# A change to a kernel

A Trainium2 kernel in Tile. Each change is traced through the code before it is run; then its result is given, and at the end why.

## The inputs

From the reference program:

~~~python
D_MODEL = 1024
BATCH = 1
SEQ = 1024
DEPTH = 1
GRID_W = 64
CTX_LEN = 256
N_HEADS = 8
HEAD_DIM = 64
ATTN_W = N_HEADS * HEAD_DIM
WIN_ROWS_MAX = 8
WIN_COLS = 16
FOURIER_GROUPS = 4
FOURIER_GROUP_DIM = 64
FOURIER_W = FOURIER_GROUPS * FOURIER_GROUP_DIM
CONV_W = 256
CONV_K = 31
N_BRANCHES = 3
NORM_EPS = 1e-6
IN_SIZES = (ATTN_W,) * 4 + (FOURIER_W,) * 2 + (CONV_W,) * 3 + (D_MODEL,) * N_BRANCHES
IN_W = sum(IN_SIZES)
kernel_name = 'hybrid_natten_fourier_conformer_prefix_block'
_drawn_inputs = setup_inputs
def setup_inputs(seed: int = 0) -> dict:
    key = jax.random.key(seed)
    ks = jax.random.split(key, 20)
    def nrm(k, shape, s):
        return jax.random.normal(k, shape, jnp.float32) * s
    return {
        'x': nrm(ks[0], (BATCH, SEQ, D_MODEL), 1.0),
        'c': nrm(ks[1], (BATCH, D_MODEL), 1.0),
        'ctx': nrm(ks[2], (BATCH, CTX_LEN, D_MODEL), 1.0),
        'c_ctx': nrm(ks[3], (D_MODEL,), 1.0),
        'w_mod': nrm(ks[4], (DEPTH, D_MODEL, 3 * D_MODEL), 0.5 * D_MODEL ** -0.5),
        'b_mod': nrm(ks[5], (DEPTH, 3 * D_MODEL), 0.01),
        'g_pre': 1.0 + nrm(ks[6], (DEPTH, D_MODEL), 0.02),
        'g_post': 1.0 + nrm(ks[7], (DEPTH, D_MODEL), 0.02),
        'w_in': nrm(ks[8], (DEPTH, D_MODEL, IN_W), D_MODEL ** -0.5),
        'rpb': nrm(ks[9], (DEPTH, N_HEADS, 2 * WIN_ROWS_MAX - 1, 2 * WIN_COLS - 1), 0.5),
        'w_four': nrm(ks[10], (DEPTH, FOURIER_W, FOURIER_W), FOURIER_W ** -0.5),
        'conv_dw': nrm(ks[11], (DEPTH, CONV_K, CONV_W), CONV_K ** -0.5),
        'conv_db': nrm(ks[12], (DEPTH, CONV_W), 0.01),
        'conv_ln_g': 1.0 + nrm(ks[13], (DEPTH, CONV_W), 0.02),
        'conv_ln_b': nrm(ks[14], (DEPTH, CONV_W), 0.01),
        'w_pw': nrm(ks[15], (DEPTH, CONV_W, CONV_W), CONV_W ** -0.5),
        'p_attn': nrm(ks[16], (DEPTH, ATTN_W, D_MODEL), ATTN_W ** -0.5),
        'p_four': nrm(ks[17], (DEPTH, FOURIER_W, D_MODEL), FOURIER_W ** -0.5),
        'p_conv': nrm(ks[18], (DEPTH, CONV_W, D_MODEL), CONV_W ** -0.5),
        'w_out': nrm(ks[19], (DEPTH, D_MODEL, D_MODEL), D_MODEL ** -0.5),
    }
def setup_inputs(seed=0):
    import zlib
    import numpy as np
    out = dict(_drawn_inputs(seed))
    spreads = {}
    factors = {'b_mod': 5.172,
     'g_pre': 6.523,
     'g_post': 25.982,
     'rpb': 5.323,
     'conv_db': 50.985,
     'conv_ln_g': 39.654,
     'conv_ln_b': 64.0}
    for name, (base, spread) in spreads.items():
        noise = np.random.default_rng([zlib.crc32(name.encode()), seed]).standard_normal(out[name].shape)
        drawn = base * np.exp(spread * noise) if base else spread * noise
        out[name] = jnp.asarray(drawn.astype(out[name].dtype))
    for name, factor in factors.items():
        out[name] = (out[name] * factor).astype(out[name].dtype)
    return out
~~~

## The kernel

This version passes the check below. Parts that the changes do not touch are left out, as marked.

~~~python
import math
from contextlib import ExitStack
import numpy as np
import concourse.bass as bass
import concourse.tile as tile
from concourse import mybir
from concourse._compat import with_exitstack
from concourse.masks import make_identity
F32 = mybir.dt.float32
F32R = mybir.dt.float32r
BF16 = mybir.dt.bfloat16
AF = mybir.ActivationFunctionType
ALU = mybir.AluOpType
PSUM = bass.MemoryType.PSUM
DRAM = bass.MemoryType.DRAM
P = 128
D = 1024
T = 1024
TC = 256
KT = D // P
EPS = 1e-6
NEG = -1.0e30
GW = 64
ROWS = T // GW
CONV_K = 31
PADL = CONV_K // 2
RPB_R0 = 5
RPB_ROWS = 26
RPB_PITCH = 32
Q0, K0, V0, GA0, UF0, GF0, CA0, CB0, GC0, SA0, SF0, SC0 = (
    0, 512, 1024, 1536, 2048, 2304, 2560, 2816, 3072, 3328, 4352, 5376,
)
COL_BSH, COL_BSC, COL_GPRE, COL_C, COL_DB, COL_LG, COL_LB, COL_DW = 0, 8, 16, 24, 32, 34, 36, 38
NCOL = COL_DW + 2 * CONV_K
def dap(ap, offset, dims):
    return bass.AP(tensor=ap.tensor, offset=ap.offset + offset, ap=dims)
def f32(ap):
    return ap.bitcast(F32)
@with_exitstack
def block_kernel(ctx: ExitStack, tc: tile.TileContext, x, ctxt, cvec, cctx, wmodt, wgate,
                 rows2, cols, w_in, rpbp, w_four, w_pw, pst, w_out, masks, bdc, bds, dcos, dsin, out):
    nc = tc.nc
    pe, act, dve, pool, sp = nc.tensor, nc.scalar, nc.vector, nc.gpsimd, nc.sync
    def after(later, earlier):
        tc.add_manual_dep(later.ins, earlier.ins.name,
                          mybir.DependencyInfo(mybir.DependencyClass.NoSync, mybir.DependencyReason.DATA),
                          reason="issue order")
    def pools(stack, **kw):
        return stack.enter_context(tc.tile_pool(reuse_waits="tile", **kw))
    dpool = ctx.enter_context(tc.tile_pool(name="dpool", bufs=1, space=DRAM))
    vd = dpool.tile([T + TC, D], F32, name="vd")
    fcd = dpool.tile([8, P, T], F32, name="fcd")
    thd = dpool.tile([16, P, T], F32, name="thd")
    rsd = dpool.tile([1, T], F32, name="rsd")
    cst = ctx.enter_context(tc.tile_pool(name="cst", bufs=1))
    wp = ctx.enter_context(tc.tile_pool(name="wp", bufs=2))
    hstack = ctx.enter_context(ExitStack())
    hp = pools(hstack, name="hp", bufs=1)
    colt = cst.tile([P, NCOL], F32, name="colt")
    sp.dma_start(colt, cols)
    ident = cst.tile([P, P], F32, name="ident")
    make_identity(nc, ident)
    mhalf = cst.tile([P, 1], F32, name="mhalf")
    pool.memset(mhalf, -0.5)
    ones = cst.tile([P, P], F32, name="ones")
    pool.memset(ones, 1.0)
    hb = cst.tile([P, 4], F32, name="hb")
    dve.tensor_scalar(out=hb, in0=colt[:, COL_LG:COL_LG + 4], scalar1=0.5, scalar2=None, op0=ALU.mult)
    hh = [hp.tile([P, T], F32R, tag=f"hh{k}", name=f"hh{k}") for k in range(KT)]
    hl = [hp.tile([P, T], F32R, tag=f"hl{k}", name=f"hl{k}") for k in range(KT)]
    def split(src, hi, lo, lo_eng=None):
        return act.copy(hi, src), (lo_eng or pool).tensor_tensor(out=lo, in0=src, in1=f32(hi), op=ALU.subtract)
    wq = []
    held = []
    state = {"raw": 0, "spl": 0}
    def wreq(ap, k, n, parts=1, lo=None):
        wq.append([ap, k, n, None, None, None, parts, lo])
        return len(wq) - 1
    def emit_raw(i):
        while state["raw"] <= min(i, len(wq) - 1):
            e = wq[state["raw"]]
            t = wp.tile([P, e[1], e[2]], F32, tag="raw", bufs=2, name=f"raw{state['raw']}")
            sp.dma_start(t, e[0])
            e[3] = t
            state["raw"] += 1
    def emit_split(i):
        while state["spl"] <= min(i, len(wq) - 1):
            j = state["spl"]
            emit_raw(j)
            e = wq[j]
            if e[6] == 0:
                state["spl"] += 1
                continue
            e[4] = wp.tile([P, e[1], e[2]], F32R, tag="whi", name=f"whi{j}")
            e[5] = wp.tile([P, e[1], e[2]], F32R, tag="wlo", name=f"wlo{j}")
            for i in range(e[6]):
                ks = slice(i * e[1] // e[6], (i + 1) * e[1] // e[6])
                ops = split(e[3][:, ks], e[4][:, ks], e[5][:, ks], e[7] or state.get("lo"))
                for op, prev in zip(ops, held):
                    after(op, prev)
            state["spl"] += 1
    def wget(i):
        emit_split(i)
        emit_raw(i + 1)
        emit_split(i + 1)
        emit_raw(i + 2)
        return wq[i][4], wq[i][5]
    def wcol(c0, parts=1):
        return wreq(w_in[:, c0:c0 + P].rearrange("(k p) c -> p k c", p=P), KT, P, parts)
    def mm3(ps, wh, wl, mh, ml, start, stop, **kw):
        pe.matmul(ps, wh, mh, start=start, stop=False, **kw)
        pe.matmul(ps, wh, ml, start=False, stop=False, **kw)
        pe.matmul(ps, wl, mh, start=False, stop=stop, **kw)
    def tokens_half(pm, wh, wl, half):
        ps = pm.tile([P, 512], F32, tag="m", name="ps")
        s = slice(half * 512, half * 512 + 512)
        for k in range(KT):
            mm3(ps, wh[:, k], wl[:, k], hh[k][:, s], hl[k][:, s], k == 0, k == KT - 1)
            if k % 2 == 1 and k < KT - 1:
                yield None
        yield ps
    def run(gen):
        ps = None
        for v in gen:
            if v is not None:
                ps = v
        return ps
    def wv(ch, kk):
        return wreq(w_in[kk * 512:(kk + 1) * 512, V0 + ch * 256:V0 + ch * 256 + 256]
                    .rearrange("(k p) c -> p k c", p=P), 4, 256, 2)
    def wdft(m, ch):
        return wreq(m[:, ch * 256:(ch + 1) * 256].rearrange("(k p) c -> p k c", p=P), 4, 256, 2)
    i_s = [[0, 0, 0] for _ in range(8)]
    i_v, i_kc, i_dft = [[0, 0], [0, 0]], [0] * 4, [[0, 0], [0, 0]]
    i_uf = [wcol(UF0 + c * P, 4) for c in range(2)]
    i_cb1 = wcol(CB0 + P)
    for n in range(2):
        for i in range(2):
            i_v[n][i] = wv(n, i)
            i_kc[2 * n + i] = wcol(K0 + (2 * n + i) * P)
    for n in range(4):
        i_dft[n // 2][n % 2] = wdft((dcos, dsin)[n % 2], n // 2)
        if n < 3:
            i_s[n][1] = wcol(SF0 + n * P, 2)
    i_gf = [wcol(GF0 + c * P, 2) for c in range(2)]
    i_k, i_q, i_ga = [0] * 4, [0] * 4, [0] * 4
    i_k[0], i_q[0] = wcol(K0), wcol(Q0)
    i_s[3][1] = wcol(SF0 + 3 * P)
    i_gc = [wcol(GC0 + c * P) for c in range(2)]
    i_k[1] = wcol(K0 + P)
    i_p = [0] * 8
    plan = [["s0", "s1", "q1", "s2"], ["k2", "g0", "q2", "s3"], ["k3", "g1", "q3", "s4"],
            ["g2", "s5", "g3", "s6"]]
    for what in sum(plan, []) + ["s7"]:
        n = int(what[1])
        if what[0] == "k":
            i_k[n] = wcol(K0 + n * P)
        elif what[0] == "q":
            i_q[n] = wcol(Q0 + n * P)
        elif what[0] == "g":
            i_ga[n] = wcol(GA0 + n * P)
        else:
            i_s[n][2] = wcol(SC0 + n * P)
    pairs = []
    i_f = [wcol(SF0 + d * P) for d in (4, 5)]
    for b, d in [(1, 6)] + [(0, d) for d in range(0, 8, 2)]:
        pairs.append((b, d, [wcol((SA0, SF0)[b] + (d + i) * P, 0) for i in range(2)]))
    for d in range(8):
        i_p[d] = wreq(pst[:, d * P:(d + 1) * P].rearrange("(k p) c -> p k c", p=P), KT, P)
    i_o1 = [wreq(w_out[kk * 256:(kk + 1) * 256, 0:512].rearrange("(k p) c -> p k c", p=P), 2, 512)
            for kk in range(4)]
    st = ExitStack()
    stm = ExitStack()
    p0 = pools(stm, name="p0", bufs=1)
    pz = pools(stm, name="pz", bufs=2)
    pst0 = pools(st, name="pst0", bufs=2, space=PSUM)
    ps0 = pools(st, name="ps0", bufs=1, space=PSUM)
    sman = ExitStack()
    sman.enter_context(tc.manual_schedule(engines={
        mybir.EngineType.PE, mybir.EngineType.Activation, mybir.EngineType.DVE, mybir.EngineType.Pool,
        mybir.EngineType.SP}))
    H = (slice(0, 512), slice(512, 1024))
    def wide(tag, name):
        return wp.tile([P, KT, P], F32, tag=tag, name=name).rearrange("p k c -> p (k c)")
    def row_load(src, tag):
        r = wide("wlo", f"sr_{tag}")[0:1]
        sp.dma_start(r, src)
        return r, p0.tile([P, D], F32, name=f"sb_{tag}")
    def row_act(b, h, ps):
        act.activation(b[:, H[h]], ps, AF.Tanh, scale=0.5)
    def row_end(b, h, ps):
        dve.scalar_tensor_tensor(out=b[:, H[h]], in0=b[:, H[h]], scalar=1.0, in1=ps, op0=ALU.add, op1=ALU.mult)
    def row_half(r, b, h):
        ps = pst0.tile([P, 512], F32, tag="tp", name="ps")
        pe.matmul(ps, ones[0:1, :], r[:, H[h]], start=True, stop=True)
        row_act(b, h, ps)
        row_end(b, h, ps)
    wts = {}
    def load_mod(kt):
        wts[kt] = []
        for s in range(2):
            if kt < 5:
                t = pz.tile([P, D], F32, tag="wmod", name="wt", bufs=NB)
            else:
                t = p0.tile([P, D], F32, tag=f"x{2 * (kt - 5) + s}", name="wt")
            sp.dma_start(t, wmodt[s * D + kt * P:s * D + (kt + 1) * P, :])
            wts[kt].append(t)
    def modulation(kt, row, av, sv, which=(0, 1)):
        m = pz.tile([P, 1], F32, tag="mm", name="m")
        for s in which:
            jk = pz.tile([P, D], F32, tag="junk", name="jk", bufs=1)
            dve.tensor_tensor_reduce(out=jk, in0=wts[kt][s], in1=row, scale=0.5,
                                     scalar=colt[:, 8 * s + kt:8 * s + kt + 1],
                                     op0=ALU.mult, op1=ALU.add, accum_out=m if s else sv[:, kt:kt + 1])
        if 1 in which:
            dve.scalar_tensor_tensor(out=av[:, kt:kt + 1], in0=m, scalar=1.0,
                                     in1=colt[:, COL_GPRE + kt:COL_GPRE + kt + 1], op0=ALU.add, op1=ALU.mult)
    def norm_load(src, i, pl):
        xt = pl.tile([P, D], F32, tag=f"x{i}", name=f"x{i}")
        sp.dma_start(xt, src[i * P:(i + 1) * P, :])
        return xt
    def norm_scale(xt, pl, jp, jtag, eng=None):
        jk = jp.tile([P, D], F32, tag=jtag, name="sq", bufs=1)
        ms = pl.tile([P, 1], F32, tag="ms", name="ms", bufs=3)
        if eng is dve:
            dve.tensor_tensor_reduce(out=jk, in0=xt, in1=xt, scale=1.0 / D, scalar=EPS, op0=ALU.mult,
                                     op1=ALU.add, accum_out=ms)
        else:
            ss = pl.tile([P, 1], F32, tag="ss", name="ss", bufs=3)
            act.activation(jk, xt, AF.Square, accum_out=ss)
            dve.tensor_scalar(out=ms, in0=ss, scalar1=1.0 / D, scalar2=EPS, op0=ALU.mult, op1=ALU.add)
        rs = pl.tile([P, 1], F32, tag="rs", name="rs", bufs=3)
        pool.tensor_tensor(out=rs, in0=ms, in1=mhalf, op=ALU.pow)
        return lambda: dve.tensor_scalar(out=xt, in0=xt, scalar1=rs, scalar2=None, op0=ALU.mult)
    av = cst.tile([P, KT], F32, name="av")
    sv = cst.tile([P, KT], F32, name="sv")
    avc = cst.tile([P, KT], F32, name="avc")
    svc = cst.tile([P, KT], F32, name="svc")
    NB, XK = 11, (4, 5, 6)
    w0 = {}
    c_ps = [[ps0.tile([P, 512], F32, name=f"c{c}_{h}") for h in range(2)] for c in range(3)]
    def w0_load(k):
        w0[k] = [pz.tile([P, 384], F32, tag="w0r", name="wr", bufs=3)]
        sp.dma_start(w0[k][0], w_in[k * P:(k + 1) * P, CA0:CA0 + 384])
    def w0_split(k):
        w0[k] += [pz.tile([P, 384], F32R, tag=f"w0{x}", name=f"w0{x}", bufs=3) for x in "hl"]
        split(*w0[k])
    xT = {}
    def turn(k, h):
        tp = pst0.tile([P, 512], F32, tag="tp", name="tp")
        for i in range(4):
            pe.transpose(tp[:, i * P:(i + 1) * P], xts[h * 4 + i][:, k * P:(k + 1) * P], ident)
        if h == 0:
            if k < 6:
                xT[k] = wide(("raw", "whi", "wlo")[k // 2], f"xT{k}")
            elif k == 6:
                xT[k] = p0.tile([P, D], F32, tag="sq", name="xT6", bufs=1)
            else:
                xT[k] = pz.tile([P, D], F32, tag="wmod", name="xT7", bufs=NB)
        act.copy(xT[k][:, H[h]], tp)
    h32s = {}
    def h_mod(k, h, eng):
        t = h32s[k, h] = pz.tile([P, 512], F32, tag="h32", name="h32", bufs=3)
        src = xT[k][:, H[h]]
        if eng is act:
            act.activation(t, src, AF.Identity, scale=av[:, k:k + 1], bias=sv[:, k:k + 1])
        else:
            dve.tensor_scalar(out=t, in0=src, scalar1=av[:, k:k + 1], scalar2=sv[:, k:k + 1],
                              op0=ALU.mult, op1=ALU.add)
    def h_split(k, h, eng=None):
        split(h32s.pop((k, h)), hh[k][:, H[h]], hl[k][:, H[h]], eng)
    def h_part(k, h, eng=None, meng=act):
        h_mod(k, h, meng)
        h_split(k, h, eng)
    def c_part(k, h):
        _, wh, wl = w0[k]
        for lo in range(2):
            for c in range(3):
                cs = slice(c * P, (c + 1) * P)
                if lo:
                    pe.matmul(c_ps[c][h], wh[:, cs], hl[k][:, H[h]], start=False, stop=k == KT - 1)
                else:
                    pe.matmul(c_ps[c][h], wh[:, cs], hh[k][:, H[h]], start=k == 0, stop=False)
                    pe.matmul(c_ps[c][h], wl[:, cs], hh[k][:, H[h]], start=False, stop=False)
# ... lines 285 to 294 left out
    def scales(i, eng=None):
        return norm_scale(xts[i], p0, p0 if eng is None else pz, "sq" if eng is None else "junk", eng)
# ... lines 297 to 389 left out
    u = [cv.tile([P, T + CONV_K - 1], F32, name=f"u{c}") for c in range(2)]
    cacc = [cva.tile([P, T], F32, name=f"cacc{c}") for c in range(2)]
# ... lines 392 to 394 left out
    def glu(c, h, ca, cb):
        th = gt.tile([P, 512], F32, tag="gth", name="th")
        act.activation(th, cb, AF.Tanh, scale=0.5)
        s = slice(PADL + h * 512, PADL + h * 512 + 512)
        dve.scalar_tensor_tensor(out=u[c][:, s], in0=th, scalar=1.0, in1=ca, op0=ALU.add, op1=ALU.mult)
    dwt = colt[:, COL_DW:COL_DW + 2 * CONV_K]
    dve.tensor_scalar(out=dwt, in0=dwt, scalar1=0.5, scalar2=None, op0=ALU.mult)
    def conv_gen(c):
        for k in range(CONV_K):
            w = dwt[:, c * CONV_K + k:c * CONV_K + k + 1]
            if k == 0:
                dve.tensor_scalar(out=cacc[c], in0=u[c][:, 0:T], scalar1=w,
                                  scalar2=colt[:, COL_DB + c:COL_DB + c + 1], op0=ALU.mult, op1=ALU.add)
            else:
                tc.keep_in_program_order(dve.scalar_tensor_tensor(
                    out=cacc[c], in0=u[c][:, k:k + T], scalar=w, in1=cacc[c], op0=ALU.mult, op1=ALU.add))
            yield
    for h in range(2):
        glu(0, h, c_ps[0][h], c_ps[2][h])
    ca1 = [cv.tile([P, 512], F32, name=f"ca1{h}") for h in range(2)]
# ... lines 415 to 417 left out
    def conv_all():
        for c in range(2):
            yield from conv_gen(c)
    conv = conv_all()
    def taps(n):
        for _ in range(n):
            next(conv, None)
# ... lines 425 to 428 left out
    kctx = [kcp.tile([P, 2, TC], F32R, name=f"kctx{p}") for p in range(4)]
    bx = ExitStack()
    hcp = pools(bx, name="hcp", bufs=1)
    ch_ = [hcp.tile([P, TC], F32R, name=f"ch{k}") for k in range(KT)]
    cl_ = [hcp.tile([P, TC], F32R, name=f"cl{k}") for k in range(KT)]
    yf = [hcp.tile([P, T], F32, name=f"yf{m}") for m in range(2)]
    fa = pools(bx, name="fa", bufs=1)
    uts = [fa.tile([P, T], F32, tag=f"fold{c}", name=f"ut{c}") for c in range(2)]
# ... lines 437 to 441 left out
    def defer(n, f):
        if now[0] is None:
            f()
        else:
            later.append((now[0] + n, f))
    def put_k(dst, ps, s):
        for h_, (a, b) in enumerate(((0, 64), (64, 0))):
            act.activation(dst[a:a + 64, h_, s], ps[a:a + 64], AF.Copy, scale=0.125)
            def low(h_=h_, a=a, b=b):
                dve.scalar_tensor_tensor(out=dst[b:b + 64, h_, s], in0=ps[a:a + 64], scalar=0.125,
                                         in1=f32(dst[a:a + 64, h_, s]), op0=ALU.mult, op1=ALU.subtract)
            defer(1, low)
    def gate_tile(wi, pmx, tmp, pre, post):
        wh, wl = wget(wi)
        for h in range(2):
            for ps in tokens_half(pmx, wh, wl, h):
                if ps is None:
                    yield
            th = tmp.tile([P, 512], F32, tag="gth", name="th")
            act.activation(th, ps, AF.Tanh, scale=0.5)
            s = slice(h * 512, h * 512 + 512)
            def gate(th=th, ps=ps, s=s):
                dve.scalar_tensor_tensor(out=th, in0=th, scalar=1.0, in1=ps, op0=ALU.add, op1=ALU.mult)
                pool.tensor_tensor(out=post(s), in0=pre(s), in1=th, op=ALU.mult)
            defer(1, gate)
            yield
    def col_tile(wi, use):
        wh, wl = wget(wi)
        for h in range(2):
            for v in tokens_half(pm, wh, wl, h):
                if v is not None:
                    use(h, v)
                yield
    def value_part(ch, wi, tiles):
        wh, wl = wget(i_v[ch][wi])
        for t in range(10):
            for kk in range(4):
                k = 4 * wi + kk
                if t < 8:
                    lh, ll = hh[k][:, t * P:(t + 1) * P], hl[k][:, t * P:(t + 1) * P]
                else:
                    lh, ll = ch_[k][:, (t - 8) * P:(t - 7) * P], cl_[k][:, (t - 8) * P:(t - 7) * P]
                mm3(tiles[t // 2][:, t % 2], lh, ll, wh[:, kk], wl[:, kk], k == 0 and t % 2 == 0,
                    k == KT - 1, skip_group_check=True)
            yield
            if wi == 1 and t % 2 == 1:
                for i in range(2):
                    vs = hb2["p"].tile([P, 2, 4, 64], F32R, tag="vs", name="vs")
                    psv = tiles[t // 2][:, i].rearrange("p (a b c) -> p a b c", a=2, b=2)
                    act.copy(vs[:, :, 0:4:3], psv)
                    dve.tensor_tensor(out=vs[:, :, 1:3], in0=psv, in1=f32(vs[:, :, 0:4:3]), op=ALU.subtract)
                    sp.dma_start(vd[(t - 1 + i) * P:(t + i) * P, ch * 512:(ch + 1) * 512],
                                 f32(vs.rearrange("p a b c -> p (a b c)")))
    def context_keys(p):
        wh, wl = wget(i_kc[p])
        ps = pm.tile([P, 256], F32, tag="m", name="ps")
        for k in range(KT):
            mm3(ps, wh[:, k], wl[:, k], ch_[k], cl_[k], k == 0, k == KT - 1)
            if k == 3:
                yield
        put_k(kctx[p], ps, slice(0, TC))
        yield
    def dft_part(ch, i, eo):
        wh, wl = wget(i_dft[ch][i])
        eo.append(pm.tile([P, 2, 256], F32, tag="m", name="eo"))
        for m in range(2):
            ms = slice(m * P, (m + 1) * P)
            for k in range(4):
                mm3(eo[i][:, m], ae[i][0][:, k, ms], ae[i][1][:, k, ms], wh[:, k], wl[:, k], k == 0, k == 3)
            yield
        if i == 0:
            return
        for m in range(2):
            pse, pso = eo[0][:, m], eo[1][:, m]
            es = b2.tile([P, 256], F32, tag="es", name="es")
            act.activation(es[:, 0:256:2], pse[:, 0:256:2], AF.Identity, bias=edge[m][:, 0:1])
            act.activation(es[:, 1:256:2], pse[:, 1:256:2], AF.Identity, bias=edge[m][:, 2:3])
            b = ch * 256
            dve.tensor_tensor(out=yf[m][:, b:b + 256], in0=es, in1=pso, op=ALU.subtract)
            if ch == 0:
                dve.tensor_tensor(out=yf[m][:, T - 1:T - 256:-1], in0=es[:, 1:], in1=pso[:, 1:], op=ALU.add)
            else:
                dve.tensor_tensor(out=yf[m][:, T - 256:T - 512:-1], in0=es, in1=pso, op=ALU.add)
                pool.tensor_copy(yf[m][:, 512:513], edge[m][:, 1:2])
    def put_th(row):
        def use(h, v):
            th = gt.tile([P, 512], F32, tag="gth", name="th")
            act.activation(th, v, AF.Tanh, scale=0.5)
            sp.dma_start(thd[row][:, h * 512:h * 512 + 512], th)
        return use
    hb2 = {}
    def main_b():
        for c in range(2):
            yield from col_tile(i_uf[c], lambda h, v: act.copy(uts[c][:, h * 512:h * 512 + 512], v))
        yield from col_tile(i_cb1, lambda h, v: glu(1, h, ca1[h], v))
        for ch in range(2):
            tiles = [pm.tile([P, 2, 256], F32, tag="m", name="ps") for _ in range(5)]
            for i in range(2):
                yield from value_part(ch, i, tiles)
                yield from context_keys(2 * ch + i)
        for n in range(4):
            if n % 2 == 0:
                eo = []
            yield from dft_part(n // 2, n % 2, eo)
            if n < 3:
                yield from col_tile(i_s[n][1], put_th(8 + n))
        for m in range(2):
            yield from gate_tile(i_gf[m], pm, gt, lambda s: yf[m][:, s], lambda s: yf[m][:, s])
            sp.dma_start(fcd[4 + m], yf[m])
    main = main_b()
    tap = {"rate": 0.0, "acc": 0.0}
    def adv(n):
        for _ in range(n):
            next(main, None)
            tap["acc"] += tap["rate"]
            while tap["acc"] >= 1.0:
                tap["acc"] -= 1.0
                taps(1)
    cxs = ExitStack()
    cx = pools(cxs, name="cx", bufs=1)
    cz = pools(cxs, name="cz", bufs=2)
    cts = [norm_load(ctxt, i, cx) for i in range(2)]
    for t in cts:
        norm_scale(t, cx, cz, "junk")()
    adv(12)
    for k in range(KT):
        adv(1)
        tp = pt_.tile([P, 256], F32, tag="t", name="tp")
        for i in range(2):
            pe.transpose(tp[:, i * P:(i + 1) * P], cts[i][:, k * P:(k + 1) * P], ident)
        h32 = cz.tile([P, 256], F32, tag="h32", name="h32")
        act.activation(h32, tp, AF.Identity, scale=avc[:, k:k + 1], bias=svc[:, k:k + 1])
        split(h32, ch_[k], cl_[k])
    cxs.close()
    tap["rate"] = 0.7
    fs_ = ExitStack()
    bp = pools(fs_, name="bp", bufs=1)
    b2 = pools(fs_, name="b2", bufs=2)
    hb2["p"] = b2
    def half_load(src, shape, tag, bp, b2, rtag=None):
        r = b2.tile(shape, F32, tag=rtag or f"cr{tag}", name=f"r_{tag}", bufs=2 if rtag else 1)
        sp.dma_start(r, src)
        hi = bp.tile(shape, F32R, name=f"h_{tag}")
        lo = bp.tile(shape, F32R, name=f"l_{tag}")
        split(r, hi, lo)
        return hi, lo
    wfh, wfl = half_load(w_four.rearrange("(k p) c -> p k c", p=P), [P, 2, 256], "wf", bp, b2)
    bch, bcl = half_load(bdc, [P, P], "bc", bp, b2)
    bsh, bsl = half_load(bds, [P, P], "bs", bp, b2)
    ef, of, alt = [], [], []
    def fold(c):
        ut = uts[c]
        e32 = b2.tile([P, 512], F32, tag="e32", name="e32", bufs=1)
        o32 = b2.tile([P, 512], F32, tag="o32", name="o32", bufs=1)
        rev = ut[:, T - 1:512:-1]
        dve.tensor_tensor(out=e32[:, 1:], in0=ut[:, 1:512], in1=rev, op=ALU.add)
        dve.tensor_tensor(out=o32[:, 1:], in0=ut[:, 1:512], in1=rev, op=ALU.subtract)
        pool.tensor_copy(e32[:, 0:1], ut[:, 0:1])
        pool.memset(o32[:, 0:1], 0.0)
        eh, el = bp.tile([P, 512], F32R, name=f"eh{c}"), bp.tile([P, 512], F32R, name=f"el{c}")
        oh, ol = bp.tile([P, 512], F32R, name=f"oh{c}"), bp.tile([P, 512], F32R, name=f"ol{c}")
        split(e32, eh, el)
        split(o32, oh, ol)
        ef.append((eh, el))
        of.append((oh, ol))
    def fold_alt(c):
        ut = uts[c]
        df = b2.tile([P, 512], F32, tag="e32", name="df", bufs=1)
        a32 = b2.tile([P, 2], F32, tag="a32", name="a32")
        pool.tensor_copy(a32[:, 0:1], ut[:, 512:513])
        dve.tensor_tensor(out=df, in0=ut[:, 0:T:2], in1=ut[:, 1:T:2], op=ALU.subtract)
        dve.tensor_reduce(out=a32[:, 1:2], in_=df, axis=mybir.AxisListType.X, op=ALU.add)
        ah, al = bp.tile([P, 2], F32R, name=f"ah{c}"), bp.tile([P, 2], F32R, name=f"al{c}")
        split(a32, ah, al)
        alt.append((ah, al))
    fold(0)
    adv(2)
    fold(1)
    adv(6)
    wch = [[None, None], [None, None]]
    for si, (bh_, bl_) in enumerate(((bch, bcl), (bsh, bsl))):
        for k in range(2):
            ps = pt_.tile([P, 256], F32, tag="t", name="ps")
            mm3(ps, bh_, bl_, wfh[:, k], wfl[:, k], True, True)
            hi = fa.tile([P, 256], F32R, name=f"wch{si}{k}")
            lo = fa.tile([P, 256], F32R, name=f"wcl{si}{k}")
            split(ps, hi, lo, dve)
            wch[si][k] = (hi, lo)
            adv(2)
    ae = []
    for si, (f, nm) in enumerate(((ef, "a"), (of, "b"))):
        fh = fa.tile([P, 4, 256], F32R, tag="fold0" if si else "foldbh", name=f"{nm}h")
        fl = fa.tile([P, 4, 256], F32R, tag="fold1" if si else "foldbl", name=f"{nm}l")
        for n in range(4):
            ps = pt_.tile([P, 256], F32, tag="t", name="ps")
            for k in range(2):
                mm3(ps, f[k][0][:, n * P:(n + 1) * P], f[k][1][:, n * P:(n + 1) * P],
                    wch[si][k][0], wch[si][k][1], k == 0, k == 1)
            split(ps, fh[:, n], fl[:, n], dve)
            if si == 0 and n > 1:
                fold_alt(n - 2)
            adv(2)
        ae.append((fh, fl))
    edge = []
    for m in range(2):
        ps = pt_.tile([P, 2], F32, tag="t", name="ps")
        for k in range(2):
            mm3(ps, wch[0][k][0][:, m * P:(m + 1) * P], wch[0][k][1][:, m * P:(m + 1) * P],
                alt[k][0], alt[k][1], k == 0, k == 1)
        ed = bp.tile([P, 3], F32, name=f"ed{m}")
        act.copy(ed[:, 0:2], ps)
        act.activation(ed[:, 2:3], ps[:, 0:1], AF.Copy, scale=-1.0)
        edge.append(ed)
        adv(2)
    for _ in main:
        tap["acc"] += 0.7
        if tap["acc"] >= 1.0:
            tap["acc"] -= 1.0
            taps(1)
    taps(2 * CONV_K)
    fs_.close()
    bs.close()
    bx.close()
    su.close()
    ats = ExitStack()
    a1 = pools(ats, name="a1", bufs=1)
    psw = pools(ats, name="psw", bufs=2, space=PSUM)
    psc = pools(ats, name="psc", bufs=1, space=PSUM)
    ppt = pools(ats, name="ppt", bufs=1, space=PSUM)
    ppv = pools(ats, name="ppv", bufs=1, space=PSUM)
    pm = pools(ats, name="pmc", bufs=2, space=PSUM)
    WJ = (24, 32, 32, 24)
    CJ = (0, 8, 24, 40)
    MJ = (0, 1, 1, 2)
    mk = a1.tile([P, 6, 384], BF16, name="mk")
    pool.dma_start(mk, masks)
    kv = {}
    def k_tile(p):
        kst = a1.tile([P, 2, T], F32R, tag="kst", name="kst", bufs=2)
        wh, wl = wget(i_k[p])
        for h in range(2):
            for v in tokens_half(pm, wh, wl, h):
                if v is not None:
                    put_k(kst, v, slice(h * 512, h * 512 + 512))
                yield
        kv[p] = [kst, [], None]
    def q_tile(p):
        wh, wl = wget(i_q[p])
        for h in range(2):
            qd = a1.tile([P, 2, 2, 4, P], F32R, tag="qd", name="qd", bufs=3)
            for v in tokens_half(pm, wh, wl, h):
                if v is None:
                    yield
                    continue
                def put(h_, a, b, v=v, qd=qd):
                    src = v[a:a + 64].rearrange("p (r j c) -> p j r c", r=8, j=4)
                    def dst(q0, hl_):
                        return qd[q0:q0 + 64, hl_, h_, :, ::-1].rearrange("p j (r c) -> p j r c", r=8)
                    act.copy(dst(a, 0), src)
                    def low():
                        pool.tensor_copy(dst(b, 0), f32(dst(a, 0)))
                        dve.tensor_tensor(out=dst(a, 1), in0=src, in1=f32(dst(a, 0)), op=ALU.subtract)
                        dve.tensor_tensor(out=dst(b, 1), in0=src, in1=f32(dst(a, 0)), op=ALU.subtract)
                    defer(1, low)
                put(0, 0, 64)
                defer(1, lambda put=put: put(1, 64, 0))
                yield
            kv[p][1].append(qd)
        vc = a1.tile([P, 2, 256], F32R, tag="vc", name="vc", bufs=2)
        sp.dma_start(f32(vc), vd[T:T + TC, p * 256:(p + 1) * 256].rearrange("(b p) e -> p b e", p=P))
        kv[p][2] = vc
    lx = ExitStack()
    bp = pools(lx, name="bp2", bufs=1)
    b2 = pools(lx, name="b4", bufs=2)
    def main_l():
        yield from k_tile(0)
        yield from q_tile(0)
        yield from col_tile(i_s[3][1], put_th(11))
        for m in range(2):
            yield from gate_tile(i_gc[m], pm, gt, lambda s: yc[m][:, s], lambda s: yc[m][:, s])
            sp.dma_start(fcd[6 + m], yc[m])
        yield from k_tile(1)
    pt_ = psw
    main = main_l()
    tap["rate"] = 0.0
    adv(2)
    pwh, pwl = half_load(w_pw.rearrange("(k p) c -> p k c", p=P), [P, 2, 256], "pw", bp, b2, "lnq")
    o32_ = bp.tile([P, P], F32, name="o32_")
    pool.memset(o32_, 1.0 / 256.0)
    omat = bp.tile([P, P], F32R, name="omat")
    act.copy(omat, o32_)
    yc = [bp.tile([P, T], F32, name=f"yc{m}") for m in range(2)]
    vs8 = bp.tile([P, 8], F32, name="vs8")
    halves = [slice(h * 512, h * 512 + 512) for h in range(2)]
    def split_ln(src):
        hi = b2.tile([P, 512], F32R, tag="lnh", name="hi", bufs=4)
        lo = b2.tile([P, 512], F32R, tag="lnl", name="lo", bufs=4)
        split(src, hi, lo)
        return hi, lo
    cs = [[split_ln(cacc[c][:, s]) for c in range(2)] for s in halves]
    sqs = [[], []]
    for h, s in enumerate(halves):
        adv(2)
        mean = pt_.tile([P, 512], F32, tag="sw", name="mean")
        for c in range(2):
            for i in range(2):
                pe.matmul(mean, omat, cs[h][c][i], start=(c + i == 0), stop=(c + i == 2))
        for c in range(2):
            dve.tensor_tensor(out=cacc[c][:, s], in0=cacc[c][:, s], in1=mean, op=ALU.subtract)
            t = b2.tile([P, 512], F32, tag="lnq", name="t")
            act.activation(t, cacc[c][:, s], AF.Square)
            sqs[h].append(split_ln(t))
    for h in range(2):
        adv(4)
        pv_ = psc.tile([P, 4, 2], F32, tag="sc", name="pv_")
        for t in range(4):
            ts_ = slice(t * P, (t + 1) * P)
            for c in range(2):
                for i in range(2):
                    pe.matmul(pv_[:, t], sqs[h][c][i][:, ts_], omat[:, 0:2], start=(c + i == 0), stop=(c + i == 2))
        dve.tensor_scalar(out=vs8[:, 4 * h:4 * h + 4], in0=pv_[:, :, 0], scalar1=EPS, scalar2=None, op0=ALU.add)
    rs8 = bp.tile([P, 8], F32, name="rs8")
    pool.tensor_tensor(out=rs8, in0=vs8, in1=mhalf[:, 0:1].to_broadcast([P, 8]), op=ALU.pow)
    sp.dma_start(rsd.rearrange("o (t p) -> p (o t)", p=P), rs8)
    rsb = bp.tile([P, T], F32, name="rsb")
    sp.dma_start(rsb, dap(rsd[0:1, 0:1], 0, [[0, P], [1, T]]))
    adv(7)
    zz = []
    for h, s in enumerate(halves):
        zz.append([])
        for c in range(2):
            z = cacc[c][:, s]
            dve.tensor_tensor(out=z, in0=z, in1=rsb[:, s], op=ALU.mult)
            th = b2.tile([P, 512], F32, tag="lnt", name="th")
            act.activation(th, z, AF.Tanh, scale=hb[:, c:c + 1], bias=hb[:, 2 + c:3 + c])
            dve.tensor_scalar(out=z, in0=z, scalar1=colt[:, COL_LG + c:COL_LG + c + 1],
                              scalar2=colt[:, COL_LB + c:COL_LB + c + 1], op0=ALU.mult, op1=ALU.add)
            dve.scalar_tensor_tensor(out=z, in0=th, scalar=1.0, in1=z, op0=ALU.add, op1=ALU.mult)
            zz[h].append(split_ln(z))
    for h, s in enumerate(halves):
        adv(4)
        for m in range(2):
            ms = slice(m * P, (m + 1) * P)
            ps = psw.tile([P, 512], F32, tag="sw", name="ps")
            for c in range(2):
                mm3(ps, pwh[:, c, ms], pwl[:, c, ms], *zz[h][c], c == 0, c == 1)
            act.activation(yc[m][:, s], ps, AF.Copy, scale=0.5)
    for _ in main:
        pass
    lx.close()
    sb.close()
    ao_stack = ExitStack()
    aop = pools(ao_stack, name="aop", bufs=1, side="right")
    attn = [aop.tile([P, T], F32, tag="attn", name="attn0", bufs=2)]
    a2 = pools(ats, name="a2", bufs=2)
    def s_tile(d):
        wh, wl = wget(i_s[d][2])
        for h in range(2):
            for v in tokens_half(pm, wh, wl, h):
                if v is not None:
                    th = a2.tile([P, 512], F32, tag="gth", name="th")
                    act.activation(th, v, AF.Tanh, scale=0.5)
                    sp.dma_start(thd[d][:, h * 512:h * 512 + 512], th)
                yield
    th3 = []
    def ga_tile(p):
        if p == 3:
            wh, wl = wget(i_ga[p])
            for h in range(2):
                for ps in tokens_half(pm, wh, wl, h):
                    if ps is None:
                        yield
                th = a2.tile([P, 512], F32, tag="th3", name="th3")
                act.activation(th, ps, AF.Tanh, scale=0.5)
                defer(1, lambda th=th, ps=ps: dve.scalar_tensor_tensor(
                    out=th, in0=th, scalar=1.0, in1=ps, op0=ALU.add, op1=ALU.mult))
                th3.append(th)
                yield
            return
        yield from gate_tile(i_ga[p], pm, a2, lambda s: attn[p][:, s], lambda s: attn[p][:, s])
        sp.dma_start(fcd[p], attn[p])
    FILL = {"k": k_tile, "q": q_tile, "s": s_tile, "g": ga_tile}
    raws = {}
    def bias_base(p, a, h_, ty):
        t = a1.tile([P, 12, 32], F32, tag=f"braw{h_}{ty}", name="braw")
        off = (2 * p + h_) * RPB_ROWS * RPB_PITCH + (RPB_R0 - 4 * a) * RPB_PITCH - 8 * ty
        sp.dma_start(t.rearrange("p a b -> p (a b)"),
                     dap(rpbp, off, [[RPB_PITCH, 8], [1, 16], [1, 384]]))
        raws[h_, ty] = t
    live = {}
    def bias_add(p, a, j, h_):
        W = WJ[j]
        bias = a2.tile([P, 12, W], F32, tag="bias", name="bias")
        pool.tensor_tensor(out=bias, in0=raws[h_, min(j, 1)][:, :, 0:W],
                           in1=mk[:, a * 3 + MJ[j], 0:12 * W].rearrange("p (r w) -> p r w", w=W), op=ALU.add)
        live["bias", h_] = bias
        if j % 3 == 0 and (p, a) != (3, 1):
            bias_base(p + a, 1 - a, h_, j // 3)
    def scores(p, a, j, h_):
        kst, qds, vc = kv[p]
        W, C = WJ[j], CJ[j]
        n = 12 * W
        r0 = 4 * a
        if h_ == 0:
            vt = a2.tile([P, 3, 256], F32R, tag="vt", name="vt", bufs=2)
# ... lines 847 to 851 left out
            live["sc"] = psc.tile([P, 2, 256], F32, tag="sc", name="pcs")
        pcs = live["sc"][:, h_]
        pw_ = psw.tile([P, n], F32, tag="sw", name="pw_")
# ... lines 855 to 862 left out
    def exps(p, a, j, h_):
# ... lines 864 to 866 left out
        mx = a2.tile([P, 2], F32, tag="mx", name="mx", bufs=3)
        dve.tensor_reduce(out=mx[:, 0:1], in_=pcs, axis=mybir.AxisListType.X, op=ALU.max)
        sb_ = a2.tile([P, n], F32, tag="sb", name="sb_")
        dve.tensor_tensor_reduce(out=sb_, in0=pw_, in1=bias.rearrange("p r w -> p (r w)"), scale=1.0,
                                 scalar=mx[:, 0:1], op0=ALU.add, op1=ALU.max, accum_out=mx[:, 1:2])
        nm = a2.tile([P, 1], F32, tag="nm", name="nm", bufs=3)
        dve.tensor_scalar(out=nm, in0=mx[:, 1:2], scalar1=-1.0, scalar2=None, op0=ALU.mult)
        pr = a2.tile([P, n + TC], F32, tag="pr", name="pr", bufs=3)
        sums = a2.tile([P, 2], F32, tag="sums", name="sums", bufs=3)
# ... lines 876 to 878 left out
    def norm(p, a, j, h_):
        pr, sums = live["pr", p, a, j, h_]
        rc = a2.tile([P, 1], F32, tag="rc", name="rc", bufs=3)
        dve.tensor_tensor(out=rc, in0=sums[:, 0:1], in1=sums[:, 1:2], op=ALU.add)
        dve.reciprocal(rc, rc)
        dve.tensor_scalar(out=pr, in0=pr, scalar1=rc, scalar2=None, op0=ALU.mult)
    def bands(j):
        return ((P, 0, 5),) if WJ[j] == 32 else ((4 * WJ[j], 0, 3), (P, 3, 5))
    def turn(p, a, j, h_):
        n, kw = 12 * WJ[j], 4 * WJ[j]
        pr, _ = live.pop(("pr", p, a, j, h_))
        tp = ppt.tile([P, 8, P], F32, tag="tp", name="tp")
        for b in range(5):
            src = pr[:, b * kw:(b + 1) * kw] if b < 3 else pr[:, n + (b - 3) * P:n + (b - 2) * P]
            pe.transpose(tp[0:(kw if b < 3 else P), b], src, ident)
        pt = a2.tile([P, 5, 2, P], F32R, tag="pt", name="pt")
        for q, b0, b1 in bands(j):
            act.copy(pt[0:q, b0:b1, 0], tp[0:q, b0:b1])
        live["pt", p, a, j, h_] = pt, tp
    def turn_lo(p, a, j, h_):
        pt, tp = live["pt", p, a, j, h_]
        for q, b0, b1 in bands(j):
            dve.tensor_tensor(out=pt[0:q, b0:b1, 1], in0=tp[0:q, b0:b1], in1=f32(pt[0:q, b0:b1, 0]),
                              op=ALU.subtract)
    def weighted(p, a, j, h_):
        vc = kv[p][2]
        kw = 4 * WJ[j]
        vt, (pt, _) = live["vt", p, a, j], live.pop(("pt", p, a, j, h_))
        if h_ == 0:
            live["pv"] = ppv.tile([P, 2, 2, P], F32, tag="pv", name="pv")
        o = live["pv"][:, h_].rearrange("p a b -> p (a b)")
        for b in range(5):
            vv = vt[0:kw, b, h_ * P:(h_ + 1) * P] if b < 3 else vc[:, b - 3, h_ * P:(h_ + 1) * P]
            mv = pt[0:(kw if b < 3 else P), b].rearrange("p a b -> p (a b)")
            pe.matmul(o, vv, mv, start=(b == 0), stop=(b == 4))
        live["o", p, a, j, h_] = o
    def swap(p, a, j, h_):
        if h_ == 0:
            live["t"] = (a2.tile([P, 256], F32, tag="pvs", name="s_"), a2.tile([P, 256], F32, tag="pvt", name="t_"))
        lo_, hi_ = ((64, 0), (0, 64))[h_]
        act.copy(live["t"][0][hi_:hi_ + 64], live["o", p, a, j, h_][lo_:lo_ + 64])
    def join(p, a, j, h_):
        s_, t_ = live["t"]
        o = live.pop(("o", p, a, j, h_))
        hi_ = (0, 64)[h_]
        dve.tensor_tensor(out=t_[hi_:hi_ + 64], in0=o[hi_:hi_ + 64], in1=s_[hi_:hi_ + 64], op=ALU.add)
        if h_ == 0:
            return
        dst = attn[p].rearrange("p (r c) -> p r c", c=GW)[:, 8 * a:8 * a + 8, 16 * j:16 * j + 16]
        pool.tensor_tensor(out=dst, in0=t_[:, 0:P][:, ::-1].rearrange("p (r c) -> p r c", c=16),
                           in1=t_[:, P:2 * P][:, ::-1].rearrange("p (r c) -> p r c", c=16), op=ALU.add)
# ... lines 930 to 935 left out
    def fill_pair(p):
        for what in plan[p]:
            yield from FILL[what[0]](int(what[1]))
    units = [(p, a, j, h_) for p in range(4) for a in range(2) for j in range(4) for h_ in range(2)]
    NU = len(units)
    cur, left = iter(()), 0
    bias_add(*units[0])
    for i in range(NU + 4):
        n = i % 16
        if n == 0:
            for _ in cur:
                pass
            if i < NU:
                cur, left = fill_pair(i // 16), 8 * len(plan[i // 16])
                if i > 0:
                    attn.append(aop.tile([P, T], F32, tag="attn", name=f"attn{i // 16}", bufs=2))
# ... lines 952 to 956 left out
        def at(lag, f):
            if 0 <= i - lag < NU:
                f(*units[i - lag])
# ... lines 960 to 984 left out
    mg = [mp.tile([P, T], F32, name=f"mg{d}") for d in range(8)]
# ... lines 986 to 989 left out
    def tmp(name):
        return d2.tile([P, 512], F32, tag="tmp", name=name)
    def slot(i, name):
        return gp.tile([P, T], F32R, tag=f"g{i}", name=name)
# ... lines 994 to 1001 left out
    def chain(eng, t, steps):
        for i0, i1, o in steps:
            eng.tensor_tensor(out=t, in0=i0, in1=i1, op=o)
    def parts(k):
        return [[f32(v) for v in bop[i][k]] for i in ((1, 1), 1, (2, 1), (2, 2))]
    def h_sums(k):
        (b11, l11), (b12, l12), _, (b22, l22) = parts(k)
        for n in (1, 2, 3):
            i = 3 * k + n - 1
            ts[n, k] = mg[7 - i // 2][:, H[i % 2]]
        t1, t2, t3 = (ts[n, k] for n in (1, 2, 3))
        chain(dve, t1, ((b12, b11, ALU.subtract), (t1, l12, ALU.add), (t1, l11, ALU.subtract)))
        chain(pool, t3, ((b22, b12, ALU.subtract), (t3, l22, ALU.add), (t3, l12, ALU.subtract)))
        chain(dve, t2, ((b22, t1, ALU.subtract), (t2, l22, ALU.add)))
    def h_last(k):
        b21, l21 = parts(k)[2]
        t2 = ts[4, k] = ts[2, k]
        chain(pool, t2, ((b21, t2, ALU.subtract), (t2, l21, ALU.add)))
    def h_split(n, *ks):
        for k in ks:
            split(ts[n, k], *bop[n][k], pool if n == 4 else dve)
    ops = {}
    def wtile(nm):
        return [wp.tile([P, KT, P], F32R, tag=t, name=nm) for t in ("whi", "wlo")]
    def put(n, name, src, hl_, j):
        dst = [v[:, 4 * j:4 * j + 4] for v in hl_]
        split(src, *dst, dve)
        ops[n, name] = dst
    def blocks(n):
        r0, r1 = (wq[i][3] for i in pairs[n][2])
        return r0[:, 0:4], r0[:, 4:8], r1[:, 0:4], r1[:, 4:8]
    def prep_a(n):
        emit_raw(pairs[n][2][1])
        a11, a12, _, _ = blocks(n)
        c0 = wtile(f"c0{n}")
        put(n, "a11", a11, c0, 0)
        put(n, "a12", a12, c0, 1)
    def wsum(n, i):
        a11, a12, a21, a22 = blocks(n)
        i0, i1, op = ((a21, a22, ALU.add), (ops.get((n, 0)), a11, ALU.subtract), (a11, a21, ALU.subtract),
                      (a12, ops.get((n, 1)), ALU.subtract))[i]
        t = d2.tile([P, 512], F32, tag="sw", name=f"w{i}", bufs=4).rearrange("p (k c) -> p k c", k=4)
        (pool if n else dve).tensor_tensor(out=t, in0=i0, in1=i1, op=op)
        ops[n, i] = t
    def prep_b(n):
        c1 = [slot(12 + i, f"c1{n}").rearrange("p (k c) -> p k c", k=8) for i in range(2)]
        put(n, "s1", ops[n, 0], c1, 0)
        put(n, "s2", ops[n, 1], c1, 1)
    def prep_c(n):
        c2 = wtile(f"c2{n}")
        put(n, "s3", ops[n, 2], c2, 0)
        put(n, "s4", ops[n, 3], c2, 1)
    def prep_d(n):
        c3 = slot(14, f"c3{n}").rearrange("p (k c) -> p k c", k=8)
        c3 = c3[:, 0:4], c3[:, 4:8]
        put(n, "a22", blocks(n)[3], c3, 0)
        emit_raw(pairs[n][2][1] + 2)
    def product(ps, n, a, b, start):
        ah, al = ops[n, a]
        for k in range(4):
            mm3(ps, ah[:, k], al[:, k], *bop[b][k], start and k == 0, k == 3, skip_group_check=True)
    def bank(name):
        return pm.tile([P, 512], F32, tag="m", name=name)
    def snap(ps, eng, name):
        t = tmp(name)
        if eng is act:
            act.copy(t, ps)
        else:
            dve.tensor_copy(t, ps)
        return t
    def emit_th(row, h, src):
        th = d2.tile([P, 512], F32, tag="th", name="th", bufs=2)
        act.activation(th, src, AF.Tanh, scale=0.5)
        sp.dma_start(row[:, H[h]], th)
    def emit_gate(n, i, h, src):
        b, d, _ = pairs[n]
        s = H[h]
        if b == 0:
            act.activation(mg[d + i][:, s], src, AF.Tanh, scale=0.5)
        else:
            emit_th(thd[8 + d + i], h, src)
    def add(eng, a, b, name):
        t = tmp(name)
        eng.tensor_tensor(out=t, in0=a, in1=b, op=ALU.add)
        return t
# ... lines 1087 to 1118 left out
    def reg(i, h):
        emit_th(thd[12 + i], h, run(tokens_half(pm, *wf[i], h)))
# ... lines 1121 to 1151 left out
    def stack_load():
        for k in range(8):
            for t, s in zip((hh, hl), H):
                sp.dma_start(f32(t[k][:, H[0]]), fcd[k][:, s])
    def stack_in(*ks):
        for k in ks:
            gh.append(slot(order[2 * k], f"gh{k}"))
            gl.append(slot(order[2 * k + 1], f"gl{k}"))
        for t, s in zip((hh, hl), H):
            for k in ks:
                split(f32(t[k][:, H[0]]), gh[k][:, s], gl[k][:, s], dve)
    NP = len(pairs)
    def go(n, *what):
        for w in what:
            step(n, w)
# ... lines 1167 to 1220 left out
    mh = [hp.tile([P, T], F32R, tag=f"hh{k}", name=f"mh{k}") for k in range(KT)]
    ml = [hp.tile([P, T], F32R, tag=f"hl{k}", name=f"ml{k}") for k in range(KT)]
    def project(d):
        wh, wl = wget(i_p[d])
        th = {}
        for h in range(2):
            for b in (1, 2):
                th[b, h] = tmp("th") if b == 1 else d2.tile([P, 512], F32, tag="sw", name="th", bufs=4)
# ... lines 1229 to 1243 left out
    def split_merged():
        d, s = done.pop(0)
        split(mg[d][:, s], mh[d][:, s], ml[d][:, s], dve)
# ... lines 1247 to 1256 left out
    p1 = [pso.tile([P, 512], F32, name=f"po{t}") for t in range(8)]
    woh = op.tile([P, KT, 512], F32R, name="woh")
    wol = op.tile([P, KT, 512], F32R, name="wol")
    for k in range(KT):
# ... lines 1261 to 1264 left out
        r = o2.tile([P, 512], F32, tag="wor", name="r")
        sp.dma_start(r, w_out[k * P:(k + 1) * P, 512:1024])
        split(r, woh[:, k], wol[:, k], dve)
    csil = cst.tile([P, KT], F32, name="csil")
    cth = cst.tile([P, KT], F32, name="cth")
    act.activation(cth, colt[:, COL_C:COL_C + KT], AF.Tanh, scale=0.5)
    dve.scalar_tensor_tensor(out=csil, in0=cth, scalar=1.0, in1=colt[:, COL_C:COL_C + KT], op0=ALU.add, op1=ALU.mult)
    gacc = op.tile([P, D], F32, name="gacc")
    for k in range(KT):
        gw = o2.tile([P, D], F32, tag="xo", name="gw")
# ... lines 1275 to 1280 left out
    for i in range(2):
        t = o2.tile([P, D], F32, tag="xo", name="grow")
        sp.dma_start(t, dap(rows2, i * D, [[0, P], [1, D]]))
        grow.append(t)
    ggb = op.tile([P, D], F32, name="ggb")
    ys, s1 = [], []
    for t in range(8):
        y = op.tile([P, 512], F32, name=f"y{t}")
        dve.tensor_copy(y, p1[t])
        sq = o2.tile([P, 512], F32, tag="osq", name="sq")
        ss = o2.tile([P, 2], F32, name=f"ss{t}", bufs=1)
# ... lines 1292 to 1294 left out
    for h in range(2):
        s = slice(h * 512, h * 512 + 512)
        ps = pso.tile([P, 512], F32, name=f"po{6 + h}")
# ... lines 1298 to 1302 left out
    for t in range(8):
        ts_ = slice(t * P, (t + 1) * P)
        xt = o2.tile([P, D], F32, tag="xo", name="xt")
        sp.dma_start(xt, x[ts_, :])
        ps = pso.tile([P, 512], F32, name=f"po{t}")
        for k in range(KT):
            mm3(ps, mh[k][:, ts_], ml[k][:, ts_], woh[:, k], wol[:, k], k == 0, k == KT - 1)
        sq = o2.tile([P, 512], F32, tag="osq", name="sq")
        act.activation(sq, ps, AF.Square, accum_out=s1[t][:, 1:2])
        v = o2.tile([P, 1], F32, tag="ov", name="v")
        dve.tensor_tensor(out=v, in0=s1[t][:, 0:1], in1=s1[t][:, 1:2], op=ALU.add)
        dve.tensor_scalar(out=v, in0=v, scalar1=1.0 / D, scalar2=16.0 * EPS, op0=ALU.mult, op1=ALU.add)
        rs = o2.tile([P, 1], F32, tag="or", name="rs")
        pool.tensor_tensor(out=rs, in0=v, in1=mhalf, op=ALU.pow)
        yg = o2.tile([P, 512], F32, tag="yg", name="yg")
        dve.tensor_tensor(out=yg, in0=ps, in1=ggb[:, 512:], op=ALU.mult)
        o = o2.tile([P, D], F32, tag="oo", name="o")
# ... lines 1320 to 1326 left out
def _masks():
    m = np.full((P, 6, 384), NEG, np.float32)
    for a in range(2):
        for jt, (j, W, C) in enumerate(((0, 24, 0), (1, 32, 8), (3, 24, 40))):
            v = m[:, a * 3 + jt, :12 * W].reshape(8, 16, 12, W)
            for r in range(8):
                rs = min(max(8 * a + r - 4, 0), ROWS - 8) - 4 * a
                for c in range(16):
                    cs = min(max(16 * j + c - 8, 0), GW - 16) - C
                    v[7 - r, 15 - c, rs:rs + 8, cs:cs + 16] = 0.0
    return m
def _constants():
    n = np.arange(512)
    ph = 2.0 * np.pi * ((n[:, None] * n[None, :]) % 1024) / 1024.0
    d = np.arange(64)
    pd = 2.0 * np.pi * ((d[:, None] * d[None, :]) % 64) / 64.0
    bc, bs = np.zeros((P, P)), np.zeros((P, P))
    for i in range(2):
        s = slice(64 * i, 64 * i + 64)
        bc[s, s], bs[s, s] = np.cos(pd) / 256.0, np.sin(pd) / 256.0
    return [a.astype(np.float32) for a in (bc, bs, np.cos(ph), np.sin(ph))]
def kernel(**inputs):
    import concourse.bacc as bacc
    from concourse.bass_utils import run_bass_kernel_spmd
    g = {k: np.asarray(v) for k, v in inputs.items()}
    def col(v, n):
        return v.reshape(n, P).T
# ... lines 1354 to 1371 left out
    for name, a in arrays.items():
        a = np.ascontiguousarray(a)
        feed[f"in_{name}_dram"] = a
        aps.append(nc.dram_tensor(f"in_{name}_dram", a.shape, mybir.dt.from_np(a.dtype), kind="ExternalInput").ap())
    o = nc.dram_tensor("out_0_dram", (T, D), F32, kind="ExternalOutput").ap()
# ... lines 1377 to 1381 left out
~~~

## The check

Each version is built for the chip and then run in the instruction-level simulator with its race detector on. The run must end, and the outputs must be finite and agree with the reference within bounds. A version can fail by a data race, a semaphore race, a deadlock, NaN or inf, wrong values, a read of memory that it has not written, or a refusal by the build. The simulator fills memory that was never written with NaN and refuses most reads of bytes that still belong to an earlier tile. Tile gives a tile its slot at its first write; tiles of one tag take their slots in the order in which the code first writes them, while other ready work may be reordered; a deadlock over slots is found when the kernel is built.

## Change 1, to the kernel above

~~~diff
--- before.py
+++ after.py
@@ -140,12 +140,11 @@
             i_kc[2 * n + i] = wcol(K0 + (2 * n + i) * P)
     for n in range(4):
         i_dft[n // 2][n % 2] = wdft((dcos, dsin)[n % 2], n // 2)
-        if n < 3:
-            i_s[n][1] = wcol(SF0 + n * P, 2)
+        if n in (0, 2):
+            i_s[n // 2][1] = wcol(SF0 + n // 2 * P, 2)
     i_gf = [wcol(GF0 + c * P, 2) for c in range(2)]
     i_k, i_q, i_ga = [0] * 4, [0] * 4, [0] * 4
     i_k[0], i_q[0] = wcol(K0), wcol(Q0)
-    i_s[3][1] = wcol(SF0 + 3 * P)
     i_gc = [wcol(GC0 + c * P) for c in range(2)]
     i_k[1] = wcol(K0 + P)
     i_p = [0] * 8
@@ -163,7 +162,7 @@
             i_s[n][2] = wcol(SC0 + n * P)
     pairs = []
     i_f = [wcol(SF0 + d * P) for d in (4, 5)]
-    for b, d in [(1, 6)] + [(0, d) for d in range(0, 8, 2)]:
+    for b, d in [(1, 6), (1, 2)] + [(0, d) for d in range(0, 8, 2)]:
         pairs.append((b, d, [wcol((SA0, SF0)[b] + (d + i) * P, 0) for i in range(2)]))
     for d in range(8):
         i_p[d] = wreq(pst[:, d * P:(d + 1) * P].rearrange("(k p) c -> p k c", p=P), KT, P)
@@ -543,8 +542,8 @@
             if n % 2 == 0:
                 eo = []
             yield from dft_part(n // 2, n % 2, eo)
-            if n < 3:
-                yield from col_tile(i_s[n][1], put_th(8 + n))
+            if n in (0, 2):
+                yield from col_tile(i_s[n // 2][1], put_th(8 + n // 2))
         for m in range(2):
             yield from gate_tile(i_gf[m], pm, gt, lambda s: yf[m][:, s], lambda s: yf[m][:, s])
             sp.dma_start(fcd[4 + m], yf[m])
@@ -716,7 +715,6 @@
     def main_l():
         yield from k_tile(0)
         yield from q_tile(0)
-        yield from col_tile(i_s[3][1], put_th(11))
         for m in range(2):
             yield from gate_tile(i_gc[m], pm, gt, lambda s: yc[m][:, s], lambda s: yc[m][:, s])
             sp.dma_start(fcd[6 + m], yc[m])
~~~

### Trace

1. Hunks in order.
 - Queue, dft loop: the SF requests become two (n=0 and n=2), filling `i_s[0][1]` and `i_s[1][1]`. Tags raw/whi/wlo keep their shapes.
 - Queue, `i_s[3][1]`: its request is gone.
 - `pairs`: gains (1, 2) at index 1, so NP goes 5 to 6, with two more raw-only requests.
 - `main_b`: `col_tile` runs for n in (0, 2), writing thd rows 8 and 9.
 - `main_l`: the eight-step `col_tile(i_s[3][1], put_th(11))` is removed.

2. Do columns and rows still match? `SF0 + n // 2 * P` gives SF0 and SF0+128, and `put_th(8 + n // 2)` gives rows 8 and 9. Pair (1, 2) requests SF0+256 and SF0+384, and `emit_th(thd[8 + d + i], h, src)` writes rows 10 and 11. `i_f` covers 12 and 13 through `reg`, and pair (1, 6) covers 14 and 15. All 16 rows have a writer.

3. Does the queue order match use? The queue holds dft0, s0, dft1, dft2, s1, dft3, gf0, gf1, K0, Q0, gc0, gc1, K1. `main_b` takes dft0, s0, dft1, dft2, s1, dft3, then gf. `main_l` takes K0, Q0, gc0, gc1, K1. These are equal. Lookahead in `wget(i)` splits i+1 into the slot of i-1, whose matmuls are already issued, including across dft1 to dft2.

4. Could `main_b` reach `dft_part` before `ae` and `edge` exist? Steps before dft: 3 column tiles x 8 = 24, plus 4 x (10+2) = 48, total 72. Advances before the final loop: 12+8+2+6+8+16+4 = 56. The dft parts therefore start only in `for _ in main`, after both lists are filled. `taps(2 * CONV_K)` still issues every remaining tap.

5. Does the new pair disturb the sums kept in mg? `h_sums` puts ts into mg[7] down to mg[2]. A pair with b=1 writes thd, not mg, so the first mg write moves later. `step` and the pair driver are partly left out; nothing is concluded from them.

6. The removed block in `main_l` also counted as steps. Which issue points move? `tokens_half` yields at k=1, 3, 5 and then the bank, so each half is 4 steps. `k_tile(0)` takes steps 1-8. `q_tile(0)` has three bare yields plus the one after `put`, twice: steps 9-16. Before the change, the SF tile was 17-24 and gc0 began at 25. Now gc0 is 17-24.

7. The calls are adv(2), then adv(2) twice (total 6), adv(4) twice (14), adv(7) (21), adv(4) (25), then `act.activation(yc[m][:, s], ps, AF.Copy, scale=0.5)` for columns 0-511 of both m. Then adv(4) (29), and the same copy for columns 512-1023.

8. Where does gc0's gate fall? In `gate_tile`, steps 17, 18 and 19 are bare yields. Step 20 issues the tanh and the gate: `pool.tensor_tensor(out=post(s), in0=pre(s), in1=th, op=ALU.mult)` with `pre(s)` = yc[0][:, 0:512]. Step 20 lies inside adv(7), which covers 15-21. The h=1 gate is step 24, inside the adv(4) covering 22-25. Step 25 leaves the gate and issues `sp.dma_start(fcd[6 + m], yc[m])` for m=0.

9. Is yc[0] written by anyone before step 20? `yc = [bp.tile([P, T], F32, name=f"yc{m}") for m in range(2)]` is only the tile call, with no memset. The printed writers are the scaled copy, first issued after step 25, and the gate itself. In the former order the h=0 gate was step 28 (after the first copies) and the h=1 gate step 32 (after the second). Now both gates of m=0 precede both copies. Dependencies follow program order, so no wait makes the gate follow the later copy; the copy instead waits as a later writer.

10. Could `defer(1, gate)` move it? With `now[0]` None, `f()` runs at once. The lines setting `now` are left out. A delay of one unit-loop step would leave fcd[6] stored ungated even in the passing version, so the immediate branch is the consistent one here.

11. The rest of `main_l`: gc1 is steps 25-32. Its h=0 gate is step 28, after the first copy; its h=1 gate is step 32, after the second. Only yc[0] is hit. `yc` is already bound as a Python name by step 20, so no name error arises.

12. Forecast: the pool multiply at step 20 reads 512 columns of yc[0] that nothing has written, on every schedule. A refused or NaN-filled read comes first. Wrong conv-gate values in fcd[6] would follow only behind it. The queue, thd rows and dft order hold.

Verdict before the run: it reads memory that it has not written, or goes out of bounds (chance of passing: 4 in 100).

### Result

The version read memory that it had not written, or went out of bounds.

~~~text
RuntimeError: Attempt to read data for sbuf tensor yc0_2545 (id: 383) accessed memory that's potentially conflicting with
  - oh0_1070 (line 601, id: 262)
  - ol0_1071 (line 601, id: 263)
~~~

## Trying a fix

Steps 8, 9 and 12 found this fault: `yc0_2545` (id 383) is the unwritten yc[0], whose bytes still belong to the closed pool's `oh0_1070` and `ol0_1071` (line 601). A repair must restore eight useful steps before gc0; `k_tile(1)` supplies them.

~~~diff
--- before.py
+++ after.py
@@ -146,6 +146,6 @@
     i_k, i_q, i_ga = [0] * 4, [0] * 4, [0] * 4
     i_k[0], i_q[0] = wcol(K0), wcol(Q0)
+    i_k[1] = wcol(K0 + P)
     i_gc = [wcol(GC0 + c * P) for c in range(2)]
-    i_k[1] = wcol(K0 + P)
     i_p = [0] * 8
     plan = [["s0", "s1", "q1", "s2"], ["k2", "g0", "q2", "s3"], ["k3", "g1", "q3", "s4"],
@@ -716,8 +716,8 @@
         yield from k_tile(0)
         yield from q_tile(0)
+        yield from k_tile(1)
         for m in range(2):
             yield from gate_tile(i_gc[m], pm, gt, lambda s: yc[m][:, s], lambda s: yc[m][:, s])
             sp.dma_start(fcd[6 + m], yc[m])
-        yield from k_tile(1)
     pt_ = psw
     main = main_l()
~~~

`k_tile(1)` takes steps 17-24, so gc0's gates return to steps 28 and 32, after the copies issued at 25 and 29. The queue moves the same way, K1 before gc0, and `kst` has two slots for its two tiles, so no space total changes. The remaining risk is the added pair (1, 2): the driver of `step` is partly left out and may treat pair numbers specially, a fault the first one would have hidden. Chance of passing: 82 in 100.

The patched version passed the check.

The patched version passed, which confirms the reordered queue and the six pairs in the simulator; it was not run on a chip. The patch cures the fault and keeps the change; gc0's overlap with the earlier layer-norm work goes to K1. "must restore eight useful steps" is false: six more steps would do, or `adv(7)` cut to `adv(1)`. "its two tiles" holds only inside `main_l`; `kst` serves four in all.

## Why change 1 failed

The deciding rule is the check's: most reads of bytes that still belong to an earlier tile are refused, the gate's read of `yc[0]` among them. Dependencies follow program order, so nothing makes a gate wait for a copy written later. Before the change only the step count kept `act.activation(yc[m][:, s], ps, AF.Copy, scale=0.5)` ahead of the gate.

A chip would be harmed by the code's order (not run): the gate multiplies stale bytes, `fcd[6]` is stored at step 25, and the copy then overwrites `yc[0]`.

The trace in hindsight. The trace's forecast was right. Steps 6 to 9 decided it, and their counts hold on a recount, as do step 4's 72 against 56 and step 11's 28 and 32 for gc1.

Step 10 rested on the left-out lines that set `now`; the refused read fits its immediate branch. Step 5 rested partly on the left-out pair driver: "the first mg write moves later" cannot be checked, since `h_sums` also writes mg. The patched version keeps the six pairs and the new SF requests, so its pass bears out step 2 and shows that, in the simulator, the left-out pair driver of step 5 takes the added pair. Step 3's queue up to Q0 is kept as well; after Q0 the patch moves K1 ahead of gc0. No second fault showed.

To carry over. When a work item is removed from, added to or moved in a generator that is advanced by fixed counts, recount at which step each later item reads its input, and compare that with where the code outside the generator writes it.
